# A change to a kernel

A Trainium2 kernel in Tile. Each change is traced through the code before it is run; then its result is given, and at the end why.

## The inputs

From the reference program:

~~~python
D_MODEL = 1024
BATCH = 1
SEQ = 1024
DEPTH = 1
CHUNK = 64
PLE_DIM = 256
HEAD_DIM = 64
SWA_HEADS = 8
SWA_KV_HEADS = 2
SWA_GROUP = SWA_HEADS // SWA_KV_HEADS
WINDOW = 128
SWA_BLOCK = WINDOW
FOX_HEADS = 8
FOX_BLOCK = 128
D_FF = 4 * D_MODEL
N_BRANCH = 2
RMS_EPS = 1e-6
SWA_Q = SWA_HEADS * HEAD_DIM
SWA_KV = SWA_KV_HEADS * HEAD_DIM
FOX_W = FOX_HEADS * HEAD_DIM
GATE_W = N_BRANCH * D_MODEL
SPLIT_POINTS = tuple(np.cumsum([SWA_Q, SWA_KV, SWA_KV, FOX_W, FOX_W, FOX_W, FOX_HEADS]).tolist())
D_IN = SPLIT_POINTS[-1] + GATE_W
N_MIXERS = 2
N_POOL_LAYERS = (DEPTH + N_MIXERS - 1) // N_MIXERS
N_GLA_LAYERS = DEPTH // N_MIXERS
POOL_WIDTH = D_MODEL
POOL_WINDOWS = (2, 4, 8, 16)
POOL_GROUPS = len(POOL_WINDOWS)
POOL_GROUP_DIM = POOL_WIDTH // POOL_GROUPS
GLA_HEADS = 4
GLA_KEY_WIDTH = D_MODEL // 2
GLA_VALUE_WIDTH = D_MODEL
GLA_HEAD_K = GLA_KEY_WIDTH // GLA_HEADS
GLA_HEAD_V = GLA_VALUE_WIDTH // GLA_HEADS
GLA_GATE_RANK = 16
GLA_GATE_NORMALIZER = 16.0
def setup_inputs(seed=0):
    out = dict(first_inputs(seed))
    for name, value in second_inputs(seed + 1).items():
        if name != "x":
            out[name + "_2"] = value
    return out
def setup_inputs(seed=0):
    import zlib
    import numpy as np
    out = dict(_drawn_inputs(seed))
    spreads = {}
    factors = {'g_mix': 7.282,
     'swa_sinks': 8.0,
     'g_mlp': 3.03,
     'g_ple': 8.0,
     'norm_w_2': 4.33,
     'pool_group_b_2': 5.348,
     'final_norm_w_2': 2.831}
    for name, (base, spread) in spreads.items():
        noise = np.random.default_rng([zlib.crc32(name.encode()), seed]).standard_normal(out[name].shape)
        drawn = base * np.exp(spread * noise) if base else spread * noise
        out[name] = __import__('jax').numpy.asarray(drawn.astype(out[name].dtype))
    for name, factor in factors.items():
        out[name] = (out[name] * factor).astype(out[name].dtype)
    return out
~~~

## The kernel

This version passes the check below. Parts that the changes do not touch are left out, as marked.

~~~python
from contextlib import ExitStack
from itertools import chain
import numpy as np
import concourse.bass as bass
import concourse.tile as tile
from concourse import mybir
from concourse._compat import with_exitstack
F32 = mybir.dt.float32
F32R = mybir.dt.float32r
ACTF = mybir.ActivationFunctionType
ALU = mybir.AluOpType
P = 128
S = 1024
D = 1024
KT = D // P
NH = S // 512
HD = 64
HEADS = 8
DFF = 4096
CH = 4
NCHUNK = DFF // (CH * P)
EPS = 1e-6
BIG = 3.0e38
PAGES = 44
NT2 = 12
IN_ORDER = [("s", 2), ("s", 3)]
for _p, _n in enumerate((2, 3, 3, 3, 5)):
    _g = sum(k == "g" for k, _ in IN_ORDER)
    IN_ORDER += [("g", _g + i) for i in range(_n)]
    IN_ORDER += [("v", _p), ("q", _p), ("k", _p)] if _p < 4 else []
class Pending:
    def __init__(self):
        self.seqs = []
    def defer(self, *steps):
        self.seqs.append(list(steps))
    def tick(self):
        for seq in list(self.seqs):
            seq.pop(0)()
            if not seq:
                self.seqs.remove(seq)
    def flush(self):
        while self.seqs:
            self.tick()
@with_exitstack
def block_kernel(ctx: ExitStack, tc: tile.TileContext, a: dict):
    nc = tc.nc
    pg = ctx.enter_context(tc.tile_pool(name="pg", bufs=PAGES))
    t2p = ctx.enter_context(tc.tile_pool(name="t2p", bufs=NT2))
    cst = ctx.enter_context(tc.tile_pool(name="cst", bufs=1))
    sm = ctx.enter_context(tc.tile_pool(name="sm", bufs=8))
    dmp = ctx.enter_context(tc.tile_pool(name="dmp", bufs=2))
    psp = ctx.enter_context(tc.tile_pool(name="psp", bufs=8, space=bass.MemoryType.PSUM))
    drm = ctx.enter_context(tc.tile_pool(name="drm", bufs=1, space=bass.MemoryType.DRAM))
    ctx.enter_context(tc.manual_schedule())
    uid = [0]
    def nop():
        pass
    def nm(s):
        uid[0] += 1
        return f"{s}_{uid[0]}"
    def page(dt=F32, name="pg"):
        return pg.tile([P, 1024], dt, tag="pg", name=nm(name))
    def half(dt=F32, name="t2"):
        return t2p.tile([P, 512], dt, tag="t2", name=nm(name))
    def bank(name="ps"):
        return psp.tile([P, 512], F32, tag="ps", name=nm(name))
    def small(n, name="sm"):
        return sm.tile([P, n], F32, tag=f"sm{n}", name=nm(name))
    def f32(ap):
        return ap.bitcast(F32)
    V, A, G, T = nc.vector, nc.scalar, nc.gpsimd, nc.tensor
    pend = Pending()
    defer, tick = pend.defer, pend.tick
    def mm(out, lhsT, rhs, start, stop):
        T.matmul(out, lhsT=lhsT, rhs=rhs, start=start, stop=stop)
    def load(out, in_):
        nc.sync.dma_start(out=out, in_=in_)
    def store(out, in_):
        defer(nop, nop, nop, lambda: nc.sync.dma_start(out=out, in_=in_))
    def const(name, shape):
        t = cst.tile(shape, F32, name=name)
        load(t, a[name])
        return t
    units = []
    def add_units(name, n):
        first = len(units)
        for i in range(n):
            units.append(a[name][i])
        return list(range(first, first + n))
    U_first = add_units("w_first", 4)
    U_in = add_units("w_in", 30)
    U_plep = add_units("w_plep", 2)
    U_bra = add_units("w_bra", 4)
    U_brb = add_units("w_brb", 4)
    U_mix = add_units("w_mix", 8)
    U_ff1, U_ff2 = [], []
    for c in range(NCHUNK):
        for i in range(CH):
            U_ff1.append(len(units))
            units.append(a["w_ff1"][c * CH + i])
        for i in range(CH):
            U_ff2.append(len(units))
            units.append(a["w_ff2"][c * CH + i])
    U_pleg = add_units("w_pleg", 8)
    U_pin, U_grp = [], []
    for i in range(16):
        U_pin.append(len(units))
        units.append(a["w_pin"][i])
        if i in (3, 11):
            U_grp.append(len(units))
            units.append(a["w_grp"][len(U_grp) - 1])
    U_pout = add_units("w_pout", 8)
    raw, hi_t, lo_t = {}, {}, {}
    ptr = {"dma": 0, "split": 0}
    pool_share = {"n": 0}
    fast = U_first + U_ff2[:CH] + U_pin[:3] + U_grp
    def w_dma(i):
        while ptr["dma"] <= min(i, len(units) - 1):
            j = ptr["dma"]
            raw[j] = page(F32, "wr")
            load(raw[j], units[j])
            ptr["dma"] += 1
    def w_lo(j):
        pool_share["n"] += 1
        eng = V if pool_share["n"] % 3 == 0 or j in fast else G
        eng.tensor_tensor(out=lo_t[j], in0=raw.pop(j), in1=f32(hi_t[j]), op=ALU.subtract)
    def w_split(j, now=False):
        hi_t[j] = page(F32R, "wh")
        lo_t[j] = page(F32R, "wl")
        def s_hi():
            A.copy(out=hi_t[j], in_=raw[j])
        def s_lo():
            w_lo(j)
        if now:
            s_hi()
            s_lo()
        else:
            defer(s_hi, s_lo)
    def w_ahead(split_to, dma_to, now=False):
        w_dma(max(dma_to, split_to))
        while ptr["split"] <= min(split_to, len(units) - 1):
            w_split(ptr["split"], now)
            ptr["split"] += 1
    def w_need(i):
        w_ahead(i, i, now=True)
        while i in raw:
            tick()
        return hi_t[i], lo_t[i]
    def w_drop(i):
        del hi_t[i], lo_t[i]
    mhalf = cst.tile([P, 1], F32, name="mhalf")
    G.memset(mhalf, -0.5)
    A.activation(out=small(1, "warm"), in_=mhalf, func=ACTF.Square)
    gmix = const("g_mix", [P, KT])
    xT, uh, ul = {}, {}, {}
    def prep_x(k):
        uh[k], ul[k] = page(F32R, "uh"), page(F32R, "ul")
        for c in ([slice(0, 512), slice(512, 1024)] if k == 0 else [slice(0, 1024)]):
            A.activation(out=uh[k][:, c], in_=xT[k][:, c], func=ACTF.Identity, scale=gmix[:, k:k + 1])
            V.scalar_tensor_tensor(out=ul[k][:, c], in0=xT[k][:, c], scalar=gmix[:, k:k + 1], in1=f32(uh[k][:, c]),
                                   op0=ALU.mult, op1=ALU.subtract)
    def sq_x(k):
        A.activation(out=xT[k], in_=xT[k], func=ACTF.Square)
        if k:
            V.tensor_tensor(out=xT[0], in0=xT[0], in1=xT[k], op=ALU.add)
            del xT[k]
    raw[0], xT[0] = page(F32, "wr"), page(F32, "xT")
    ptr["dma"] = 1
    for t, src in ((xT[0], a["xT"][0]), (raw[0], units[0])):
        load(t[:, 0:512], src[:, 0:512])
    load(xT[0][:, 512:1024], a["xT"][0][:, 512:1024])
    load(raw[0][:, 512:1024], units[0][:, 512:1024])
    for k in range(1, KT):
        if k % 2 == 0:
            w_dma(k // 2)
        xT[k] = page(F32, "xT")
        load(xT[k], a["xT"][k])
    ident = const("ident", [P, P])
    tri = const("tri", [P, P])
    ones = cst.tile([P, P], F32, name="ones")
    G.memset(ones, 1.0)
    wf_raw = half(F32, "wfr")
    load(wf_raw[:, 0:64], a["w_f"])
    wf = page(F32R, "wf")
    wfv = wf.rearrange("p (k c) -> p k c", k=KT)
    def prep_forget():
        G.memset(f32(wf), 0.0)
        rv = wf_raw[:, 0:64].rearrange("p (k c) -> p k c", k=KT)
        A.copy(out=wfv[:, :, 0:8], in_=rv)
        V.tensor_tensor(out=wfv[:, :, 8:16], in0=rv, in1=f32(wfv[:, :, 0:8]), op=ALU.subtract)
    bfor = const("b_forget", [P, HEADS])
    sink = const("sinks", [P, HEADS])
    cmask = const("cmask", [P, P])
    poolb = const("pool_b", [P, KT])
    pools = const("pool_s", [P, KT])
    rcnt = const("rcnt", [P, 64])
    def rsqrt_mean(ss, r=None):
        n = ss.shape[1]
        t = small(n, "rt")
        V.tensor_scalar(out=t, in0=ss, scalar1=1.0 / D, scalar2=EPS, op0=ALU.mult, op1=ALU.add)
        r = small(n, "rr") if r is None else r
        G.tensor_tensor(out=r, in0=t, in1=mhalf.to_broadcast([P, n]), op=ALU.pow)
        return r
    grp_ps = [[bank("g0") for _ in range(2)] for _ in range(3)]
    def first_cols(k, m):
        c = slice((k % 2) * 512 + m * P, (k % 2) * 512 + (m + 1) * P)
        return hi_t[k // 2][:, c], lo_t[k // 2][:, c]
    r_b = page(F32, "r_b")
    r1 = cst.tile([P, KT], F32, name="r1")
    def root_x():
        ps = bank("ss")
        for t in range(KT):
            mm(ps[:, t:t + 1], xT[0][:, t * P:(t + 1) * P], ones[:, 0:1], True, True)
        rsqrt_mean(ps[:, 0:KT], r1)
        xT.clear()
    def spread(r, dst, hf):
        ps = bank("rb")
        for j in range(4):
            t = hf * 4 + j
            T.matmul(ps[:, j * P:(j + 1) * P], lhsT=r[:, t:t + 1].to_broadcast([P, P]), rhs=ident, start=True, stop=True)
        V.tensor_copy(out=dst[:, hf * 512:(hf + 1) * 512], in_=ps)
    hi_t[0], lo_t[0] = page(F32R, "wh"), page(F32R, "wl")
    ptr["split"] = 1
    V.tensor_copy(out=hi_t[0][:, 0:512], in_=raw[0][:, 0:512])
    prep_x(0)
    V.tensor_tensor(out=lo_t[0][:, 0:512], in0=raw[0][:, 0:512], in1=f32(hi_t[0][:, 0:512]), op=ALU.subtract)
    A.copy(out=hi_t[0][:, 512:1024], in_=raw[0][:, 512:1024])
    V.tensor_tensor(out=lo_t[0][:, 512:1024], in0=raw[0][:, 512:1024], in1=f32(hi_t[0][:, 512:1024]), op=ALU.subtract)
    del raw[0]
    w_dma(1)
    for k in range(KT):
        if k + 1 < KT:
            if k % 2 == 1:
                w_ahead(k // 2 + 1, k // 2 + 2, now=True)
            prep_x(k + 1)
        sq_x(k)
        for m in range(3):
            lh, ll = first_cols(k, m)
            for h in range(2):
                mm(grp_ps[m][h], lh, uh[k][:, h * 512:(h + 1) * 512], k == 0, False)
            for h in range(2):
                mm(grp_ps[m][h], lh, ul[k][:, h * 512:(h + 1) * 512], False, False)
            for h in range(2):
                mm(grp_ps[m][h], ll, uh[k][:, h * 512:(h + 1) * 512], False, k == KT - 1)
            if k == KT - 1 and m == 0:
                root_x()
        if k == 5:
            prep_forget()
    spread(r1, r_b, 0)
    spread(r1, r_b, 1)
    def act_pairs(h):
        return [(uh[k][:, h * 512:(h + 1) * 512], ul[k][:, h * 512:(h + 1) * 512]) for k in range(KT)]
    def ws_half(ps, wts, acts):
        n = len(wts)
        for k in range(n):
            (wh, wl), (xh, xl) = wts[k], acts[k]
            mm(ps, wh, xh, k == 0, False)
            mm(ps, wh, xl, False, False)
            mm(ps, wl, xh, False, k == n - 1)
            yield 0.65
    def ws_both(ps, wts, acts):
        n = len(wts)
        for k in range(n):
            wh, wl = wts[k]
            for h in range(2):
                mm(ps[h], wh, acts[h][k][0], k == 0, False)
            for h in range(2):
                mm(ps[h], wh, acts[h][k][1], False, False)
            for h in range(2):
                mm(ps[h], wl, acts[h][k][0], False, k == n - 1)
            yield 1.3
    def drive(gen):
        for _ in gen:
            tick()
    def w_cols(u, nk=KT, c=P):
        hv = hi_t[u].rearrange("p (k c) -> p k c", k=nk)
        lv = lo_t[u].rearrange("p (k c) -> p k c", k=nk)
        return lambda m: [(hv[:, k, m * P:(m + 1) * P], lv[:, k, m * P:(m + 1) * P]) for k in range(nk)]
    def as_rows(ps, acts, wts):
        n = len(acts)
        for k in range(n):
            (xh, xl), (wh, wl) = acts[k], wts[k]
            for f in range(2):
                mm(ps[f], xh, wh[:, f * 512:(f + 1) * 512], k == 0, False)
            for f in range(2):
                mm(ps[f], xh, wl[:, f * 512:(f + 1) * 512], False, False)
            for f in range(2):
                mm(ps[f], xl, wh[:, f * 512:(f + 1) * 512], False, k == n - 1)
            yield 1.3
    def split_page(src, n=1, name="sp"):
        h, l = page(F32R, name + "h"), page(F32R, name + "l")
        A.copy(out=h, in_=src)
        V.tensor_tensor(out=l, in0=src, in1=f32(h), op=ALU.subtract)
        return h, l
    HS = [slice(0, 64), slice(64, 128)]
    def evac_qk(ps, hf, scale, tiles):
        t = half(F32, "qk")
        c = slice(hf * 512, (hf + 1) * 512)
        V.scalar_tensor_tensor(out=t, in0=ps, scalar=scale, in1=r_b[:, c], op0=ALU.mult, op1=ALU.mult)
        def s_hi():
            for hd in range(2):
                A.copy(out=tiles[hd][HS[hd], c], in_=t[HS[hd]])
        def s_lo():
            for hd in range(2):
                V.tensor_tensor(out=tiles[hd][HS[1 - hd], c], in0=t[HS[hd]],
                                in1=f32(tiles[hd][HS[hd], c]), op=ALU.subtract)
        return s_hi, s_lo
    def evac_q(ps, hf, tiles):
        defer(*evac_qk(ps, hf, -(HD ** -0.5), tiles))
    def evac_k(ps, hf, X, Y):
        s_hi, s_lo = evac_qk(ps, hf, 1.0, X)
        c = slice(hf * 512, (hf + 1) * 512)
        def s_swap():
            for hd in range(2):
                for i in range(2):
                    nc.sync.dma_start(out=f32(Y[hd][HS[i], c]), in_=f32(X[hd][HS[1 - i], c]))
        defer(s_hi, s_lo, s_swap)
    def evac_v(ps, hf):
        t = half(F32, "vT")
        c = slice(hf * 512, (hf + 1) * 512)
        V.tensor_tensor(out=t, in0=ps, in1=r_b[:, c], op=ALU.mult)
        return t
    def v_turn(t, Vp):
        ps = bank("vt")
        for j in range(4):
            T.transpose(ps[:, j * P:(j + 1) * P], t[:, j * P:(j + 1) * P], ident)
        dst = Vp.rearrange("p (n c) -> p n c", c=P)
        src = ps.rearrange("p (n d) -> p n d", d=HD)
        def s_hi():
            A.copy(out=dst[:, :, 0:HD], in_=src)
        def s_lo():
            V.tensor_tensor(out=dst[:, :, HD:P], in0=src, in1=f32(dst[:, :, 0:HD]), op=ALU.subtract)
        defer(s_hi, s_lo)
# ... lines 334 to 339 left out
    def ev_first():
        for h in range(2):
            evac_k(grp_ps[0][h], h, swa["X"], swa["Y"])
        yield 0.0
        swaQ[0] = [page(F32R, "qS") for _ in range(2)]
        for h in range(2):
            evac_q(grp_ps[2][h], h, swaQ[0])
            yield 0.0
        for h in range(2):
            vts.append(evac_v(grp_ps[1][h], h))
            yield 0.0
        grp_ps.clear()
    done = set()
    c_dram = drm.tile([HEADS, S], F32, name="c_dram")
    oa_dram = drm.tile([4, P, 1024], F32, name="oa_dram")
    ob_dram = drm.tile([4, P, 1024], F32, name="ob_dram")
    def rest(n):
        for _ in range(n):
            yield 0.0
    def gen_forget():
# ... lines 360 to 404 left out
        yield 0.0
        V.scalar_tensor_tensor(out=L, in0=y, scalar=0.0, in1=q, op0=ALU.min, op1=ALU.subtract)
        yield 0.0
        yield from rest(8)
        ps = bank("cs")
        T.matmul(ps[:, 0:64], lhsT=tri, rhs=L, start=True, stop=False)
        for t in range(KT - 1):
            n = KT - 1 - t
            T.matmul(ps[:, (t + 1) * 8:64].rearrange("p (n h) -> p n h", n=n), lhsT=ones,
                     rhs=L[:, t * 8:(t + 1) * 8].unsqueeze(1).to_broadcast([P, n, HEADS]), start=False, stop=t == KT - 2)
        cc = half(F32, "cc")[:, 0:64]
        V.tensor_copy(out=cc.rearrange("p (h t) -> p h t", h=HEADS), in_=ps[:, 0:64].rearrange("p (t h) -> p h t", h=HEADS))
        yield from rest(4)
        ps = bank("ct")
        T.transpose(ps[0:64, 0:P], cc, ident)
        ct = half(F32, "ct")
        V.tensor_copy(out=ct[0:64, 0:P], in_=ps[0:64, 0:P])
        nc.sync.dma_start(out=c_dram.rearrange("h (t s) -> (h t) s", t=KT), in_=ct[0:64, 0:P])
        yield 0.1
    def gen_proj(u, evac):
        i = None if u is None else U_in[IN_ORDER.index(u)]
        if i is not None:
            w_need(i)
            w_ahead(i, i + 2)
            wts = w_cols(i)(0)
        else:
            wts = [first_cols(k, 3) for k in range(KT)]
            w_ahead(U_in[0], U_in[0] + 1)
        for hf in range(2):
            ps = bank("pj")
            for n, c in enumerate(ws_half(ps, wts, act_pairs(hf))):
                if n == 4 and i is not None and (hf == 0 or i == U_in[-1]):
                    w_ahead(i + 1 + hf, i + 2 + hf)
                yield c
            evac(ps, hf)
        if i is not None:
            w_drop(i)
        else:
            for j in U_first:
                w_drop(j)
    pair = {}
    def gen_pair(p):
        d = pair[p] = {}
        d["V"] = [page(F32R, "vF") for _ in range(2)]
        vt = {}
        def ev_v(ps, hf):
            vt[hf] = evac_v(ps, hf)
        yield from gen_proj(("v", p), ev_v)
        d["Q"] = [page(F32R, "qF") for _ in range(2)]
        n = 0
        for c in gen_proj(("q", p), lambda ps, hf: evac_q(ps, hf, d["Q"])):
            yield c
            n += 1
            if n in (2, 4):
                v_turn(vt[n // 2 - 1], d["V"][n // 2 - 1])
                yield 0.45
        d["X"] = [page(F32R, "kX") for _ in range(2)]
        d["Y"] = [page(F32R, "kY") for _ in range(2)]
        yield from gen_proj(("k", p), lambda ps, hf: evac_k(ps, hf, d["X"], d["Y"]))
    def gen_q(t):
        swaQ[t] = [page(F32R, "qS") for _ in range(2)]
        yield from gen_proj(("s", t) if t > 1 else None, lambda ps, hf: evac_q(ps, hf, swaQ[t]))
    def gen_start():
        side = chain(ev_first(), gen_forget())
        for c in chain(gen_q(1), gen_q(2), gen_q(3), gen_gate(0), gen_gate(1)):
            yield c
            yield next(side, 0.0)
        yield from side
    gate_dram = drm.tile([16, P, S], F32, name="gate_dram")
    def gen_gate(n):
        t = page(F32, "gate")
        def ev(ps, hf):
            c = slice(hf * 512, (hf + 1) * 512)
            V.tensor_tensor(out=t[:, c], in0=ps, in1=r_b[:, c], op=ALU.mult)
            if hf:
                store(gate_dram[n], t)
        yield from gen_proj(("g", n), ev)
    pp_dram = drm.tile([KT, P, D], F32, name="pp_dram")
    pT = []
    def gen_pT(split):
        for k in range(2):
            if split:
                pT[k] = split_page(pT[k], name="pT")
            else:
                pT.append(page(F32, "pT"))
                load(pT[k], a["pT"][k])
            yield 0.0
    oas = {}
    oar = {}
    def fetch_oa(i):
        oar[i] = page(F32, "oar")
        load(oar[i], oa_dram[i])
    def split_oa(i):
        u, hf = divmod(i, 2)
        oas[hf, u] = split_page(oar.pop(i), name="oa")
    def gen_ple():
        acts = pT
        for i in U_plep:
            w_need(i)
        w_ahead(U_plep[-1], U_bra[1])
        wts = [(hi_t[i], lo_t[i]) for i in U_plep]
        for t in range(KT):
            c = slice(t * P, (t + 1) * P)
            if t < 4:
                fetch_oa(t)
            ps = [bank("pp") for _ in range(2)]
            yield from as_rows(ps, [(h_[:, c], l_[:, c]) for h_, l_ in acts], wts)
            o = page(F32, "pp")
            A.copy(out=o[:, 0:512], in_=ps[0])
            V.tensor_copy(out=o[:, 512:1024], in_=ps[1])
            store(pp_dram[t], o)
            if 2 <= t < 6:
                split_oa(t - 2)
            if t >= 2:
                w_ahead(min(U_bra[0] + (t - 2) // 2, U_bra[2]), min(U_bra[1] + (t - 2) // 2, U_bra[3]))
        for i in U_plep:
            w_drop(i)
    negT = [page(F32, "negT") for _ in range(2)]
    swab = half(F32, "swab")
    load(swab[:, 0:256], a["swa_tab"])
    for h in range(HEADS):
        G.tensor_scalar(out=negT[h // 4][:, (h % 4) * 256:(h % 4 + 1) * 256], in0=swab[:, 0:256],
                        scalar1=2.0 ** (-8.0 * (h + 1) / HEADS), scalar2=None, op0=ALU.mult)
    oa = {}
    class Swa:
        LAGS = (0, 1, 3, 5)
        def __init__(self, u, g, n):
            self.u, self.g, self.n = u, g, n
            self.need = "start" if u else None
            self.cost = [0.45, 0.0, 0.45, 0.45]
        def s0(self):
            u, g, n = self.u, self.g, self.n
            base = max(n - 1, 0) * P
            w = 256 if n else P
            ps = bank("s")
            self.S = half(F32, "S")
            self.nm, self.z = small(2, "nm"), small(4, "z")
            for i in range(2):
                q = swaQ[2 * u + i][g][:, n * P:(n + 1) * P]
                o = ps[:, i * 256:(i + 1) * 256]
                mm(o, q, swa["X"][g][:, base:base + 256], True, False)
                mm(o, q, swa["Y"][g][:, base:base + 256], False, True)
            yield 0.45
            for i in range(2):
                h = 4 * g + 2 * u + i
                V.tensor_tensor_reduce(
                    out=self.S[:, i * 256:i * 256 + w], in0=ps[:, i * 256:i * 256 + w],
                    in1=negT[h // 4][:, (h % 4) * 256 + 256 - w:(h % 4 + 1) * 256], scale=1.0,
                    scalar=nsink[:, h:h + 1], op0=ALU.add, op1=ALU.min, accum_out=self.nm[:, i:i + 1])
            h = 4 * g + 2 * u
            V.tensor_tensor(out=self.z[:, 2:4], in0=sink[:, h:h + 2], in1=self.nm, op=ALU.add)
            for i in range(2):
                A.activation(out=self.S[:, i * 256:i * 256 + w], in_=self.S[:, i * 256:i * 256 + w],
                             func=ACTF.Exp, bias=self.nm[:, i:i + 1], scale=-1.0, accum_out=self.z[:, i:i + 1])
            A.activation(out=self.z[:, 2:4], in_=self.z[:, 2:4], func=ACTF.Exp)
        def s1(self):
            w = 256 if self.n else P
            V.tensor_tensor(out=self.z[:, 0:2], in0=self.z[:, 0:2], in1=self.z[:, 2:4], op=ALU.add)
            V.reciprocal(out=self.z[:, 0:2], in_=self.z[:, 0:2])
            sv = self.S.rearrange("p (i s) -> p i s", i=2)[:, :, 0:w]
            G.tensor_tensor(out=sv, in0=sv, in1=self.z[:, 0:2].unsqueeze(2).to_broadcast([P, 2, w]), op=ALU.mult)
            yield 0.0
        def s2(self):
            nk = 2 if self.n else 1
            ps = bank("t")
            for kt in range(nk):
                for i in range(2):
                    T.transpose(ps[:, (kt * 2 + i) * P:(kt * 2 + i + 1) * P],
                                self.S[:, i * 256 + kt * P:i * 256 + (kt + 1) * P], ident)
            yield 0.45
            self.ph, self.pl = half(F32R, "ph"), half(F32R, "pl")
            c = slice(0, nk * 256)
            A.copy(out=self.ph[:, c], in_=ps[:, c])
            V.tensor_tensor(out=self.pl[:, c], in0=ps[:, c], in1=f32(self.ph[:, c]), op=ALU.subtract)
        def s3(self):
            u, g, n = self.u, self.g, self.n
            nk = 2 if n else 1
            base = max(n - 1, 0)
            ps = bank("o")
            for kt in range(nk):
                j = base + kt
                v = swa["V"][j // 4].rearrange("p (t h c) -> p t h c", t=4, h=2)[:, j % 4, g]
                mm(ps[:, 0:256], v, self.ph[:, kt * 256:(kt + 1) * 256], kt == 0, False)
                mm(ps[:, 0:256], v, self.pl[:, kt * 256:(kt + 1) * 256], False, kt == nk - 1)
            yield 0.45
            if (u, n // 4) not in oa:
                oa[u, n // 4] = page(F32, "oa")
            t = half(F32, "ot")
            A.copy(out=t[0:64, 0:256], in_=ps[64:128, 0:256])
            dst = oa[u, n // 4].rearrange("p (t s) -> p t s", t=2)[HS[g], :, (n % 4) * P:(n % 4 + 1) * P]
            V.tensor_tensor(out=dst, in0=ps[0:64, 0:256].rearrange("p (t s) -> p t s", t=2),
                            in1=t[0:64, 0:256].rearrange("p (t s) -> p t s", t=2), op=ALU.add)
            if (u, n, g) == (1, 6, 0):
                fetch_c(0, 0)
            if n % 4 == 3 and g == 1:
                o = oa.pop((u, n // 4))
                store(oa_dram[u * 2 + n // 4], o)
    ob, cb = {}, {}
    def fetch_c(p, hd):
        if (p, hd) not in cb:
            cb[p, hd] = page(F32, "cb")
            load(cb[p, hd], c_dram[2 * p + hd:2 * p + hd + 1].to_broadcast([P, S]))
    class Fox:
        LAGS = (0, 1, 2, 3)
        def __init__(self, p, hd, Gq):
            self.p, self.hd, self.G = p, hd, Gq
            self.need = ("k", p)
            self.L = [256 * Gq + P, 256 * Gq + 2 * P]
            w = sum(sum(self.chunks(n)) for n in self.L) * 0.43 / 512
            self.cost = [w, 0.0, 0.109 * (4 * Gq + 3), 0.43 * (Gq + 1)]
        @staticmethod
        def chunks(n):
            if n <= 512:
                return [max(n, 256)]
            return [n - 256, 256] if n < 768 else [512, n - 512]
        def s0(self):
            p, hd, Gq = self.p, self.hd, self.G
            fetch_c(p, hd)
            if Gq == 2 and p * 2 + hd < 7:
                fetch_c(*divmod(p * 2 + hd + 1, 2))
            B = cb[p, hd]
            d = pair[p]
            if Gq < 2:
                t = page(F32, "S")
                self.S = [t[:, i * 512:(i + 1) * 512] for i in range(2)]
            else:
                self.S = [page(F32, "S") for _ in range(2)]
            self.z = small(2, "zf")
            for i in range(2):
                n, L = 2 * Gq + i, self.L[i]
                D_ = dmp.tile([P, P], F32, tag="dm", name=nm("dm"))
                G.tensor_tensor(out=D_, in0=B[:, L - P:L], in1=cmask, op=ALU.add)
                St = self.S[i]
                q = d["Q"][hd][:, n * P:(n + 1) * P]
                last, c0 = None, 0
                for w in self.chunks(L):
                    ps = bank("s")
                    mm(ps[:, 0:w], q, d["X"][hd][:, c0:c0 + w], True, False)
                    mm(ps[:, 0:w], q, d["Y"][hd][:, c0:c0 + w], False, True)
                    yield 0.43 * w / 512
                    cuts = [(c0, min(c0 + w, L - P), B), (max(c0, L - P), min(c0 + w, L), None)]
                    for x0, x1, b in cuts:
                        if x1 <= x0:
                            continue
                        nxt = small(1, "mi")
                        V.tensor_tensor_reduce(
                            out=St[:, x0:x1], in0=ps[:, x0 - c0:x1 - c0], in1=D_ if b is None else b[:, x0:x1], scale=1.0,
                            scalar=BIG if last is None else last, op0=ALU.add, op1=ALU.min, accum_out=nxt)
                        last = nxt
                    c0 += w
                A.activation(out=St[:, 0:L], in_=St[:, 0:L], func=ACTF.Exp, bias=last, scale=-1.0,
                             accum_out=self.z[:, i:i + 1])
        def s1(self):
            V.reciprocal(out=self.z, in_=self.z)
            for i, L in enumerate(self.L):
                if self.G < 2:
                    V.tensor_scalar(out=self.S[i][:, 0:L], in0=self.S[i][:, 0:L], scalar1=self.z[:, i:i + 1],
                                    scalar2=None, op0=ALU.mult)
                else:
                    G.tensor_tensor(out=self.S[i][:, 0:L], in0=self.S[i][:, 0:L],
                                    in1=self.z[:, i:i + 1].to_broadcast([P, L]), op=ALU.mult)
            yield 0.0
        def s2(self):
            nk = 2 * self.G + 2
            self.ph, self.pl = [], []
            for j0 in range(0, nk, 4):
                self.ph.append(page(F32R, "ph"))
                self.pl.append(page(F32R, "pl"))
                for j in range(j0, min(j0 + 4, nk), 2):
                    ps = bank("t")
                    blocks = [(j, 1), (j, 0), (j + 1, 1), (j + 1, 0)][:3 if j == nk - 2 else 4]
                    for n, (jj, i) in enumerate(blocks):
                        T.transpose(ps[:, n * P:(n + 1) * P], self.S[i][:, jj * P:(jj + 1) * P], ident)
                    yield 0.109 * len(blocks)
                    w = len(blocks) * P
                    c = slice((j - j0) * 256, (j - j0) * 256 + w)
                    A.copy(out=self.ph[-1][:, c], in_=ps[:, 0:w])
                    V.tensor_tensor(out=self.pl[-1][:, c], in0=ps[:, 0:w], in1=f32(self.ph[-1][:, c]), op=ALU.subtract)
                    if w < 512:
                        c = slice((j - j0) * 256 + w, (j - j0) * 256 + 512)
                        G.memset(f32(self.ph[-1][:, c]), 0.0)
                        G.memset(f32(self.pl[-1][:, c]), 0.0)
            self.S = None
        def s3(self):
            p, hd, Gq = self.p, self.hd, self.G
            nk = 2 * Gq + 2
            ps = bank("o")
            for j in range(nk):
                v = pair[p]["V"][j // 4].rearrange("p (t h c) -> p t h c", t=4, h=2)[:, j % 4, hd]
                c = slice((j % 4) * 256, (j % 4 + 1) * 256)
                mm(ps[:, 0:256], v, self.ph[j // 4][:, c], j == 0, False)
                mm(ps[:, 0:256], v, self.pl[j // 4][:, c], False, j == nk - 1)
                yield 0.215
            if p not in ob:
                ob[p] = page(F32, "ob")
            t = half(F32, "ot")
            A.copy(out=t[0:64, 0:256], in_=ps[64:128, 0:256])
            V.tensor_tensor(out=ob[p][HS[hd], Gq * 256:(Gq + 1) * 256], in0=ps[0:64, 0:256], in1=t[0:64, 0:256],
                            op=ALU.add)
            if hd == 1 and Gq == (0 if p == 3 else 3):
                src = ob.pop(p).rearrange("p (g i c) -> p g i c", i=2, c=P)
                dst = ob_dram[p].rearrange("p (g i c) -> p g i c", i=2, c=P)
                for i in range(2):
                    store(dst[:, :, i], src[:, :, 1 - i])
    attn_units = [Swa(u, g, n) for u in range(2) for n in range(KT) for g in range(2)]
    attn_units += [Fox(p, hd, Gq if (p, hd) != (3, 1) else 3 - Gq) for p in range(4) for hd in range(2) for Gq in range(4)]
    fillers = [("start", gen_start, 60.3)]
    for kind, n in IN_ORDER:
        if kind == "g" and n > 1:
            fillers.append((("g", n), lambda n=n: gen_gate(n), 10.4))
            if n in (12, 14):
                fillers.append((("pT", n), lambda n=n: gen_pT(n == 14), 0.0))
        elif kind == "k":
            fillers.append((("k", n), lambda n=n: gen_pair(n), 32.1))
    fillers.append(("ple", gen_ple, 20.8))
    fstate = {"cum": 0.0, "i": 0, "gen": None}
    def fill_step():
        if fstate["i"] >= len(fillers):
            return False
        if fstate["gen"] is None:
            fstate["gen"] = fillers[fstate["i"]][1]()
        try:
            fstate["cum"] += next(fstate["gen"])
            tick()
        except StopIteration:
            key = fillers[fstate["i"]][0]
            defer(nop, nop, nop, lambda: done.add(key))
            fstate["gen"] = None
            fstate["i"] += 1
        return True
    def fill_until(key):
        while key not in done:
            assert fill_step()
        pend.flush()
    LEAD, TAIL = 18.5, 12.0
    total_fill = sum(f[2] for f in fillers)
    total_attn = sum(sum(x.cost) for x in attn_units)
    def feed(x):
        while fstate["cum"] < LEAD + (total_fill - LEAD - TAIL) * x / total_attn:
            if not fill_step():
                break
    nsink = cst.tile([P, HEADS], F32, name="nsink")
    V.tensor_scalar(out=nsink, in0=sink, scalar1=-1.0, scalar2=None, op0=ALU.mult)
    feed(0.0)
    pend.flush()
    acum = 0.0
    N = len(attn_units)
    for step in range(N + 3):
        for st, lag in ((3, 5), (3, 3), (2, 3), (2, 2), (1, 1), (0, 0)):
            i = step - lag
            if not 0 <= i < N:
                continue
            x = attn_units[i]
            if lag != x.LAGS[st]:
                continue
            if st == 0 and x.need is not None and x.need not in done:
                fill_until(x.need)
            for c in getattr(x, f"s{st}")():
                acum += c
                tick()
                feed(acum)
                if step >= N - 1:
                    fill_step()
    while fstate["i"] < len(fillers):
        fill_step()
    uh.clear()
    ul.clear()
    def split_halves(src, dst, i):
        for hf in range(2):
            if (hf, i // 2) not in dst:
                dst[hf, i // 2] = (page(F32R, "bh"), page(F32R, "bl"))
            h_, l_ = (x[:, (i % 2) * 512:(i % 2 + 1) * 512] for x in dst[hf, i // 2])
            c = slice(hf * 512, (hf + 1) * 512)
            A.copy(out=h_, in_=src[:, c])
            V.tensor_tensor(out=l_, in0=src[:, c], in1=f32(h_), op=ALU.subtract)
    def inner_acts(d, hf):
        return [tuple(x[:, (i % 2) * 512:(i % 2 + 1) * 512] for x in d[hf, i // 2]) for i in range(4)]
    gt = {}
    def load_gate(n):
        if n < 16:
            gt[n] = page(F32, "gate")
            load(gt[n], gate_dram[n])
            A.activation(out=gt[n], in_=gt[n], func=ACTF.Sigmoid)
    obs, ya, mix = {}, {}, {}
    pend.flush()
    load_gate(0)
    for m in range(KT):
        i = U_bra[m // 2]
        w_need(i)
        load_gate(2 * m + 2)
        ps = [bank("ya") for _ in range(2)]
        w_ahead(min(i + 1 + m % 2, U_brb[-1]), i + 2)
        drive(ws_both(ps, w_cols(i, 4, 256)(m % 2), [inner_acts(oas, h) for h in range(2)]))
        for h in range(2):
            if (h, m // 2) not in ya:
                ya[h, m // 2] = page(F32, "ya")
            V.tensor_tensor(out=ya[h, m // 2][:, (m % 2) * 512:(m % 2 + 1) * 512], in0=ps[h],
                            in1=gt[2 * m][:, h * 512:(h + 1) * 512], op=ALU.mult)
        del gt[2 * m]
        if m % 2:
            w_drop(i)
        if m % 2 == 0:
            t = page(F32, "obr")
            load(t, ob_dram[m // 2])
            split_halves(t, obs, m // 2)
    oas.clear()
    gh_ = {}
    def load_half(j):
        if j < 16:
            hf, m = divmod(j, KT)
            gh_[j] = half(F32, "gth")
            load(gh_[j], gate_dram[2 * m + 1][:, hf * 512:(hf + 1) * 512])
            A.activation(out=gh_[j], in_=gh_[j], func=ACTF.Sigmoid)
    load_half(0)
    load_half(1)
    for hf in range(2):
        for m in range(KT):
            j = hf * KT + m
            if m % 2 == 0:
                mix[hf, m // 2] = (page(F32R, "mxh"), page(F32R, "mxl"))
            i = U_brb[m // 2]
            w_need(i)
            load_half(j + 2)
            ps = bank("yb")
            if hf == 0:
                w_ahead(min(i + 1, U_brb[-1]), min(i + 1, U_brb[-1]))
            elif m >= 2:
                w_ahead(U_mix[0] + m - 2, U_mix[0] + m - 1)
            drive(ws_half(ps, w_cols(i, 4, 256)(m % 2), inner_acts(obs, hf)))
            g = gh_.pop(j)
            V.tensor_tensor(out=g, in0=ps, in1=g, op=ALU.mult)
            def links(m=m, hf=hf, g=g):
                h_, l_ = (x[:, (m % 2) * 512:(m % 2 + 1) * 512] for x in mix[hf, m // 2])
                y = ya[hf, m // 2][:, (m % 2) * 512:(m % 2 + 1) * 512]
                def s0():
                    V.tensor_tensor(out=g, in0=g, in1=y, op=ALU.add)
                    if m % 2:
                        del ya[hf, m // 2]
                def s1():
                    A.copy(out=h_, in_=g)
                def s2():
                    V.tensor_tensor(out=l_, in0=g, in1=f32(h_), op=ALU.subtract)
                return s0, s1, s2
            defer(*links())
            if hf == 1 and m % 2:
                w_drop(i)
        for k2 in range(2):
            del obs[hf, k2]
    def half_acts(d, t):
        out = []
        for k in range(KT):
            h_, l_ = d[t // 4, k // 2]
            c = slice((k % 2) * 512 + (t % 4) * P, (k % 2) * 512 + (t % 4 + 1) * P)
            out.append((h_[:, c], l_[:, c]))
        return out
    def mov_acts(d, hf):
        out = []
        for k in range(KT):
            h_, l_ = d[hf, k // 2]
            c = slice((k % 2) * 512, (k % 2 + 1) * 512)
            out.append((h_[:, c], l_[:, c]))
        return out
    def bcast_row(name):
        t = page(F32, name)
        load(t, a[name].to_broadcast([P, D]))
        return t
    def turn(u, t, dst, rows=False):
        hf = t // 4
        if rows:
            dst[t] = (page(F32R, "th"), page(F32R, "tl"))
        for kq in range(2):
            ps = bank("tr")
            for kk in range(4):
                T.transpose(ps[:, kk * P:(kk + 1) * P], u[kq][:, kk * P:(kk + 1) * P], ident)
# ... lines 879 to 896 left out
    def row_acts(d, t):
        return [tuple(x[:, k * P:(k + 1) * P] for x in d[t]) for k in range(KT)]
    H = {}
    gml = bcast_row("g_mlp")
    def stat(src, ss):
        for q in range(2):
            j = half(F32, "sq")
            A.activation(out=j, in_=src[:, q * 512:(q + 1) * 512], func=ACTF.Square, accum_out=ss[:, q:q + 1])
    def add_halves(out, ss):
        v = ss.rearrange("p (t h) -> p t h", h=2)
        V.tensor_tensor(out=out.unsqueeze(2), in0=v[:, :, 0:1], in1=v[:, :, 1:2], op=ALU.add)
    def rsqrt_halves(ss, r):
        add_halves(r, ss)
        rsqrt_mean(r, r)
    class Turns:
        def __init__(self, dst, gain, rows=False):
            self.dst, self.gain, self.rows, self.next, self.u = dst, gain, rows, 0, None
        def make(self, upto):
            t = self.next
            if self.u is None and t < min(upto, KT):
                self.u = [half(F32, "u") for _ in range(2)]
                for q in range(2):
                    c = slice(q * 512, (q + 1) * 512)
                    V.tensor_tensor(out=self.u[q], in0=H[t][:, c], in1=self.gain[:, c], op=ALU.mult)
        def turn(self):
            if self.u is not None:
                turn(self.u, self.next, self.dst, self.rows)
                self.u = None
                self.next += 1
        def upto(self, t):
            while self.next < t:
                self.make(t)
                self.turn()
    def row_pairs(acts, wts):
        ps = [[bank("rp") for _ in range(2)] for _ in range(2)]
        def run():
            for k, (wh, wl) in enumerate(wts):
                for i in range(2):
                    xh, xl = acts[i][k]
                    for f in range(2):
                        mm(ps[i][f], xh, wh[:, f * 512:(f + 1) * 512], k == 0, False)
                    for f in range(2):
                        mm(ps[i][f], xl, wh[:, f * 512:(f + 1) * 512], False, False)
                    for f in range(2):
                        mm(ps[i][f], xh, wl[:, f * 512:(f + 1) * 512], False, k == len(wts) - 1)
                    yield 1.3
        return ps, run()
    def row_tiles(acts_of, wts, upto=KT):
        ps, run = row_pairs([acts_of(0), acts_of(1)], wts)
        for _ in run:
            yield 0, None
        yield 0, ps[0]
        yield 1, ps[1]
        for t in range(2, upto):
            ps = [bank("rt") for _ in range(2)]
            for _ in as_rows(ps, acts_of(t), wts):
                yield t, None
            yield t, ps
# ... lines 955 to 958 left out
    ss2, r2 = cst.tile([P, 2 * KT], F32, name="ss2"), cst.tile([P, KT], F32, name="r2")
    def load_x(t):
        if t < KT:
            H[t] = page(F32, "h")
            load(H[t], a["x"][t])
# ... lines 964 to 990 left out
    def root2():
        add_halves(r2, ss2)
        V.tensor_scalar(out=r2, in0=r2, scalar1=1.0 / D, scalar2=EPS, op0=ALU.mult, op1=ALU.add)
        V.reciprocal(out=r2, in_=r2)
    u3 = {}
    ss3 = cst.tile([P, 2 * KT], F32, name="ss3")
    r3 = cst.tile([P, KT], F32, name="r3")
    def ev_ff(ps, fh, fl, c):
        r = half(F32, "re")
        A.activation(out=r, in_=ps, func=ACTF.Relu)
        f = half(F32, "ff")
        def s0():
            V.scalar_tensor_tensor(out=f, in0=ps, scalar=0.0, in1=r, op0=ALU.max, op1=ALU.mult)
        def s1():
            A.copy(out=fh[:, c], in_=f)
        def s2():
            V.tensor_tensor(out=fl[:, c], in0=f, in1=f32(fh[:, c]), op=ALU.subtract)
        defer(s0, s1, s2)
    for c in range(NCHUNK):
        F = [(page(F32R, "fh"), page(F32R, "fl")) for _ in range(CH)]
# ... lines 1011 to 1077 left out
        F = None
# ... lines 1079 to 1083 left out
    x2_dram = drm.tile([KT, P, D], F32, name="x2_dram")
    u4 = {}
    ssf, ss4 = (cst.tile([P, 2 * KT], F32, name=x) for x in ("ssf", "ss4"))
    rf, r4 = (cst.tile([P, KT], F32, name=x) for x in ("rf", "r4"))
# ... lines 1088 to 1092 left out
    def load_pp(t):
        if t < KT:
            pp[t] = page(F32, "ppr")
            load(pp[t], pp_dram[t])
    def embed(t, ps):
        sg = [half(F32, "sg") for _ in range(2)]
        for f in range(2):
            c = slice(f * 512, (f + 1) * 512)
            A.activation(out=sg[f], in_=ps[f], func=ACTF.Sigmoid, scale=r3[:, t:t + 1])
            V.tensor_tensor(out=sg[f], in0=sg[f], in1=pp[t][:, c], op=ALU.mult)
            V.tensor_tensor(out=H[t][:, c], in0=sg[f], in1=H[t][:, c], op=ALU.add)
        del pp[t]
    def after(t):
        st = {}
        def s0():
            stat(H[t], ssf[:, 2 * t:2 * t + 2])
        def s1():
            rsqrt_halves(ssf[:, 2 * t:2 * t + 2], rf[:, t:t + 1])
        def s2():
            st["x"] = page(F32, "x2")
            if t < KT - 1:
                G.tensor_tensor(out=st["x"], in0=H[t], in1=rf[:, t:t + 1].to_broadcast([P, D]), op=ALU.mult)
                G.tensor_tensor(out=st["x"], in0=st["x"], in1=gf, op=ALU.mult)
            else:
                V.scalar_tensor_tensor(out=st["x"], in0=H[t], scalar=rf[:, t:t + 1], in1=gf, op0=ALU.mult, op1=ALU.mult)
        def s3():
            nc.sync.dma_start(out=x2_dram[t], in_=st["x"])
            stat(st["x"], ss4[:, 2 * t:2 * t + 2])
            st.clear()
        def s4():
            rsqrt_halves(ss4[:, 2 * t:2 * t + 2], r4[:, t:t + 1])
        def s5():
            G.tensor_tensor(out=r4[:, t:t + 1], in0=r4[:, t:t + 1], in1=rf[:, t:t + 1], op=ALU.mult)
# ... lines 1126 to 1160 left out
    Y = {}
    def pooled(ps, g):
        U = page(F32, "U")
# ... lines 1164 to 1166 left out
        win = 2 << g
        st = {"s": U, "w": 1}
        h_, l_ = page(F32R, "poh"), page(F32R, "pol")
        def dbl():
            s, w = st["s"], st["w"]
            n = page(F32, "win")
            V.tensor_tensor(out=n[:, w:S], in0=s[:, w:S], in1=s[:, 0:S - w], op=ALU.add)
            V.tensor_copy(out=n[:, 0:w], in_=s[:, 0:w])
            st["s"], st["w"] = n, 2 * w
        def mean():
            s = st["s"]
            o = page(F32, "po")
            V.scalar_tensor_tensor(out=o, in0=s, scalar=1.0 / win, in1=U, op0=ALU.mult, op1=ALU.subtract)
            V.tensor_tensor(out=s[:, 0:win], in0=s[:, 0:win], in1=rcnt[:, g * 16:g * 16 + win], op=ALU.mult)
            V.tensor_tensor(out=o[:, 0:win], in0=s[:, 0:win], in1=U[:, 0:win], op=ALU.subtract)
            st["o"] = o
        def s_hi():
            A.copy(out=h_, in_=st["o"])
        def s_lo():
            V.tensor_tensor(out=l_, in0=st["o"], in1=f32(h_), op=ALU.subtract)
            st.clear()
        defer(*([dbl] * (g + 1)), mean, s_hi, s_lo)
        return h_, l_
    def silu_gate(ps, m):
        o = page(F32, "sl")
        for h in range(2):
            c = slice(h * 512, (h + 1) * 512)
            s = half(F32, "sgm")
            V.tensor_tensor(out=o[:, c], in0=ps[h], in1=r_b4[:, c], op=ALU.mult)
            A.activation(out=s, in_=o[:, c], func=ACTF.Sigmoid)
            V.scalar_tensor_tensor(out=o[:, c], in0=o[:, c], scalar=pools[:, m:m + 1], in1=s,
                                   op0=ALU.mult, op1=ALU.mult)
        return o
# ... lines 1200 to 1258 left out
                def s1(m=m, c=c, y=y):
                    A.copy(out=Y[m][0][:, c], in_=y)
                def s2(m=m, c=c, y=y):
                    V.tensor_tensor(out=Y[m][1][:, c], in0=y, in1=f32(Y[m][0][:, c]), op=ALU.subtract)
# ... lines 1263 to 1269 left out
    def load_x2(t):
        if t < KT:
            H[t] = page(F32, "x2r")
            load(H[t], x2_dram[t])
    rl, ssl = cst.tile([P, KT], F32, name="rl"), cst.tile([P, 2 * KT], F32, name="ssl")
    fw = bcast_row("final_norm_w_2")
    def add_res(t, f, ps):
        c = slice(f * 512, (f + 1) * 512)
        V.tensor_tensor(out=H[t][:, c], in0=ps, in1=H[t][:, c], op=ALU.add)
    def finish(t):
        def s1():
            rsqrt_halves(ssl[:, 2 * t:2 * t + 2], rl[:, t:t + 1])
        def s2():
            V.scalar_tensor_tensor(out=H[t], in0=H[t], scalar=rl[:, t:t + 1], in1=fw, op0=ALU.mult, op1=ALU.mult)
            nc.sync.dma_start(out=a["out"][t], in_=H.pop(t))
        return lambda: stat(H[t], ssl[:, 2 * t:2 * t + 2]), s1, s2
    def y_acts(t):
        return [(Y[m][0][:, t * P:(t + 1) * P], Y[m][1][:, t * P:(t + 1) * P]) for m in range(KT)]
# ... lines 1288 to 1323 left out
def _tiles(w, nk):
    c = 1024 // nk
    K, N = w.shape
    return np.ascontiguousarray(w.reshape(nk, P, N // c, c).transpose(2, 1, 0, 3)).reshape(N // c, P, 1024)
# ... lines 1328 to 1383 left out
_NAMES = ["x", "p", "g_mix", "w_in", "b_forget", "swa_sinks", "w_br_swa", "w_br_fox", "w_mix_out", "g_mlp",
          "w_ff1", "w_ff2", "g_ple", "w_ple_gate", "w_ple_proj", "g_final", "norm_w_2", "pool_in_w_2",
          "pool_group_w_2", "pool_group_b_2", "pool_scale_2", "pool_out_w_2", "final_norm_w_2"]
def kernel(**inputs):
    import concourse.bacc as _bacc
    import concourse.tile as _tile
    from concourse.bass_utils import run_bass_kernel_spmd as _run
    nc = _bacc.Bacc("TRN2", target_bir_lowering=False, num_devices=1)
    laid = _layout(**{n: np.asarray(inputs[n]) for n in _NAMES})
    arrays, aps = {}, {}
    for name, v in laid.items():
        v = np.ascontiguousarray(v)
        arrays[f"in_{name}_dram"] = v
        aps[name] = nc.dram_tensor(f"in_{name}_dram", v.shape, F32, kind="ExternalInput").ap()
    aps["out"] = nc.dram_tensor("out_0_dram", (KT, P, D), F32, kind="ExternalOutput").ap()
# ... lines 1399 to 1403 left out
~~~

## The check

Each version is built for the chip and then run in the instruction-level simulator with its race detector on. The run must end, and the outputs must be finite and agree with the reference within bounds. A version can fail by a data race, a semaphore race, a deadlock, NaN or inf, wrong values, a read of memory that it has not written, or a refusal by the build. The simulator fills memory that was never written with NaN and refuses most reads of bytes that still belong to an earlier tile. Tile gives a tile its slot at its first write; tiles of one tag take their slots in the order in which the code first writes them, while other ready work may be reordered; a deadlock over slots is found when the kernel is built.

## Change 1, to the kernel above

~~~diff
--- before.py
+++ after.py
@@ -148,6 +148,8 @@
         return hi_t[i], lo_t[i]
     def w_drop(i):
         del hi_t[i], lo_t[i]
+    ones = cst.tile([P, P], F32, name="ones")
+    G.memset(ones, 1.0)
     mhalf = cst.tile([P, 1], F32, name="mhalf")
     G.memset(mhalf, -0.5)
     A.activation(out=small(1, "warm"), in_=mhalf, func=ACTF.Square)
@@ -177,8 +179,6 @@
         load(xT[k], a["xT"][k])
     ident = const("ident", [P, P])
     tri = const("tri", [P, P])
-    ones = cst.tile([P, P], F32, name="ones")
-    G.memset(ones, 1.0)
     wf_raw = half(F32, "wfr")
     load(wf_raw[:, 0:64], a["w_f"])
     wf = page(F32R, "wf")
@@ -527,7 +527,7 @@
                         scalar1=2.0 ** (-8.0 * (h + 1) / HEADS), scalar2=None, op0=ALU.mult)
     oa = {}
     class Swa:
-        LAGS = (0, 1, 3, 5)
+        LAGS = (0, 1, 3, 6)
         def __init__(self, u, g, n):
             self.u, self.g, self.n = u, g, n
             self.need = "start" if u else None
@@ -750,7 +750,7 @@
     acum = 0.0
     N = len(attn_units)
     for step in range(N + 3):
-        for st, lag in ((3, 5), (3, 3), (2, 3), (2, 2), (1, 1), (0, 0)):
+        for st, lag in ((3, 6), (3, 3), (2, 3), (2, 2), (1, 1), (0, 0)):
             i = step - lag
             if not 0 <= i < N:
                 continue
~~~

### Trace

1. The diff, hunk by hunk.
 - `ones` ([P, P] in `cst`, bufs=1) and its `G.memset` move above `mhalf`; the old lines go.
 - `Swa.LAGS[3]` goes from 5 to 6, touching `ph`/`pl` (tag `t2`, 12 slots), `swa["V"]` and `oa` pages (tag `pg`, 44 slots).
 - The step loop's tuple (3, 5) becomes (3, 6).

2. `ones`: does any reader precede the write, or does the name change? The readers are `root_x` (`ones[:, 0:1]`) and the `lhsT=ones` matmuls in `gen_forget`, both later. `cst` and `G` exist before the new place. The memset to SBUF is a legal GpSimd operation and its neighbour, the `mhalf` memset, touches other bytes. Closed.

3. Is every `s3` still reached exactly once? There are 32 Swa units and 32 Fox units, so N = 64 and steps run 0..66. Unit 0 runs `s3` at step 6, unit 15 at 21, and unit 31 at 37. At (3, 3) a Swa unit has `LAGS[3]` = 6 and is skipped; at (3, 6) a Fox unit has 3 and is skipped. The last Fox unit, 63, runs `s3` at step 66 through (3, 3). No stage is lost or doubled.

4. Are the producers still in front? For unit j, `s2` at j+3 writes `ph`/`pl` and `s3` at j+6 reads them. `swa["V"]` is only read later than before. The writer of the first V lines is partly left out, but a later reader cannot make it worse.

5. Can the 12 `t2` slots close a cycle? First, the kind of pool: `uh[0]` lives from the first projection through all fillers while far more than 44 pages are made in tag `pg`. So reuse cannot be a strict ring; a freed slot is taken. A cycle needs 12 live tiles, each with a use later in code order, when a thirteenth is first written.

6. Swa's share at step n, middle of the run, say n = 20. Before `s3(14)`: `ph`/`pl` of 14, 15, 16 make 6, and `S` of 17, 18, 19 makes 3, total 9. The matmuls of unit 14 finish reading its pair before `ot` is written: 7 + 1 = 8. After `ot` is read and the transposes of `s2(17)` have read `S(17)`, `s2(17)` adds a pair: 4 + 2 + 2 = 8. Then `s0(20)` adds one: 9. With lag 5 the peak was 7. The first trips climb to this peak only at step 5 or 6.

7. Fillers on top. After "start" comes `gen_pair(0)`: `vt[0]` and `vt[1]` are live together between the end of v and q's second yield, 2 halves; 9 + 2 = 11. `v_turn` at yields 2 and 4 reads both before q's first `qk` half at yield 8. A `qk` half lives for two ticks and the next comes eight yields later, so it counts 1. The gate fillers use pages only. That closes for units 16 to 31.

8. During "start" (units 0 to 15), `ev_first` is over early: feed(0.0) spends 18.5 of cost first. `gen_q(2)` and `gen_q(3)` add one short `qk` each. `gen_forget` is partly left out; how many halves its chain holds cannot be counted. The printed tail holds `cc`, then `ct`, one or two at a time. Slack is 3 where it was 5, so this is the narrow place, but no printed line fills it.

9. Pages. `swa["V"][1]` and the `oa[1, 1]` page now last to step 37. Does that overrun 44? At that point pair 0 has 8 pages and pair 1 is partly made: cost 60.3 + 32.1 + 31.2 = 123.6 is reached before v1 starts, and the cumulative fill near step 36 is about 136, so 2 to 4 pages. Two more pages stay below the later state around step 39, when pair 1 is nearing its full 8 beside pair 0 and the same Fox tiles. Closed.

10. Order of side effects. `fetch_c(0, 0)` sits in `s3` of unit 28, now step 34; Fox unit 32 calls it at step 32 and the `not in cb` guard stops a second load. That guard already fired at step 33. `oa_dram` stores are deferred four ticks past step 37; `fetch_oa` is in "ple", the last filler. `small` tiles end at `s1`, unchanged.

11. PSUM: `bank("o")` is still one bank written and drained within the same `s3`; the shift adds no simultaneous bank. At step 37 Swa's `s3` finishes before Fox's begins.

12. Weighing: the riskiest access is the third live `ph`/`pl` pair; the count 9 + 2 = 11 ≤ 12 closes it on the printed lines. The remaining doubt is a slot deadlock inside the unseen part of `gen_forget`. The forecast is a pass.

Verdict before the run: it passes the check (chance of passing: 73 in 100).

### Result

The version passed the check.

## Why change 1 passed

A near version produced NaN or inf:

~~~text
NonfiniteError: ob_dram_386 has 131072 nan elements, 100%
~~~

From that version to this one:

~~~diff
--- before.py
+++ after.py
@@ -149,4 +149,6 @@
     def w_drop(i):
         del hi_t[i], lo_t[i]
+    ones = cst.tile([P, P], F32, name="ones")
+    G.memset(ones, 1.0)
     mhalf = cst.tile([P, 1], F32, name="mhalf")
     G.memset(mhalf, -0.5)
@@ -178,6 +180,4 @@
     ident = const("ident", [P, P])
     tri = const("tri", [P, P])
-    ones = cst.tile([P, P], F32, name="ones")
-    G.memset(ones, 1.0)
     wf_raw = half(F32, "wfr")
     load(wf_raw[:, 0:64], a["w_f"])
@@ -606,5 +606,5 @@
             load(cb[p, hd], c_dram[2 * p + hd:2 * p + hd + 1].to_broadcast([P, S]))
     class Fox:
-        LAGS = (0, 1, 2, 4)
+        LAGS = (0, 1, 2, 3)
         def __init__(self, p, hd, Gq):
             self.p, self.hd, self.G = p, hd, Gq
@@ -751,5 +751,5 @@
     N = len(attn_units)
     for step in range(N + 3):
-        for st, lag in ((3, 6), (3, 4), (2, 3), (2, 2), (1, 1), (0, 0)):
+        for st, lag in ((3, 6), (3, 3), (2, 3), (2, 2), (1, 1), (0, 0)):
             i = step - lag
             if not 0 <= i < N:
~~~

The easy place to break a lag change is the end of the step loop. `for step in range(N + 3)` with N = 64 ends at step 66, so a stage runs for its last unit only if the unit index plus the lag is at most 66. Swa's new lag of 6 belongs to units 0 to 31, so its last `s3` runs at step 37. Fox keeps `LAGS = (0, 1, 2, 3)`, and the `(3, 3)` entry runs unit 63's `s3` at step 66, the last trip.

The near version had Fox lag 4 and `(3, 4)`. Unit 63 would then need step 67, which does not exist. That unit is p = 3, hd = 1, Gq = 0, exactly the one that meets `Gq == (0 if p == 3 else 3)` and stores `ob_dram[3]`. The slice is never written. Its 128 × 1024 = 131072 elements match the message's count and its 100%. The read is likely `load(t, ob_dram[m // 2])` at m = 6; the message does not name it. The rule comes from the code, and NaN for unwritten memory from the check's description.

The longer Swa lag also raises the `t2` peak from 7 to 9 of 12 slots, with room for the two `vt` halves.

On a chip. No chip run of this version is shown, and a pass in the simulator leaves that open.

The trace in hindsight. The forecast was right. Step 3 decided it: with 67 trips, Swa's last `s3` falls at step 37 and Fox's at step 66, which is the very edge the near version crossed. Recounted, the 9 live `t2` halves against 7, the 11 with `vt`, the 123.6 of fill cost before v1 and about 136 near step 36 all hold. Step 4 leans on a partly left-out writer of the first V, and step 8 leaves `gen_forget`'s live halves uncounted. The pass settles step 8's slot-deadlock doubt for the build, without showing how many halves are live there.

To carry over. When a software-pipelined loop's stage lag changes, add the lag to the last unit index of the class that uses it and compare with the loop's last trip, checking whether that last stage carries the only store of a buffer. Then recount the pool slots that the longer-lived tiles hold.
